# A change to a kernel

A Trainium2 kernel in Tile. Each change is traced through the code before it is run; then its result is given, and at the end why.

## The inputs

From the reference program:

~~~python
D_MODEL = 1024
BATCH = 1
SEQ = 512
DEPTH = 1
DEC_BATCH = 1
DEC_SEQ = 64
PAST_LEN = 512
CHUNK = 64
HEAD_DIM = 64
N_HEADS = D_MODEL // HEAD_DIM
RWKV_W = N_HEADS * HEAD_DIM
LORA_W = 64
LORA_A = 64
LORA_G = 128
SHIFT_W = 3 * RWKV_W + LORA_W + LORA_A + LORA_G
GMLP_W = D_MODEL
GMLP_CHUNK = 128
GMLP_GC = 128
GMLP_GROUPS = GMLP_W // GMLP_GC
IN_W = SHIFT_W + 2 * GMLP_W + 2 * D_MODEL
D_FF = -(-8 * D_MODEL // (3 * 256)) * 256
RMS_EPS = 1e-6
GN_EPS = 64e-5
LN_EPS = 1e-5
kernel_name = "rwkv7_gmlp_griffin_merge_stream_step"
_drawn_inputs = setup_inputs
def setup_inputs(seed: int = 0) -> dict:
    key = jax.random.key(seed)
    ks = jax.random.split(key, 32)
    nrm = lambda k, shape, s: jax.random.normal(k, shape, jnp.float32) * s
    L = DEPTH
    return {
        "x_prompt": nrm(ks[0], (BATCH, SEQ, D_MODEL), 1.0),
        "x_sample": nrm(ks[1], (DEC_BATCH, DEC_SEQ, D_MODEL), 1.0),
        "state_shift": nrm(ks[2], (L, DEC_BATCH, 1, SHIFT_W), 1.0),
        "state_wkv": nrm(ks[3], (L, DEC_BATCH, N_HEADS, HEAD_DIM, HEAD_DIM), 0.1),
        "g_pre_mix": 1.0 + nrm(ks[4], (L, D_MODEL), 0.05),
        "w_in": nrm(ks[5], (L, D_MODEL, IN_W), D_MODEL ** -0.5),
        "mu_shift": jax.random.uniform(ks[6], (L, SHIFT_W), jnp.float32),
        "w0": jax.random.uniform(ks[7], (L, RWKV_W), jnp.float32, -4.0, -0.5),
        "w_lora_w": nrm(ks[8], (L, LORA_W, RWKV_W), 0.5 * LORA_W ** -0.5),
        "a0": nrm(ks[9], (L, RWKV_W), 0.1),
        "w_lora_a": nrm(ks[10], (L, LORA_A, RWKV_W), 0.5 * LORA_A ** -0.5),
        "w_lora_g": nrm(ks[11], (L, LORA_G, RWKV_W), LORA_G ** -0.5),
        "k_k": 0.85 + nrm(ks[12], (L, RWKV_W), 0.05),
        "k_a": 1.0 + nrm(ks[13], (L, RWKV_W), 0.05),
        "r_k": nrm(ks[14], (L, N_HEADS, HEAD_DIM), 0.1),
        "gn_g": 1.0 + nrm(ks[15], (L, RWKV_W), 0.05),
        "gn_b": nrm(ks[16], (L, RWKV_W), 0.01),
        "ln_v_g": 1.0 + nrm(ks[17], (L, GMLP_W), 0.05),
        "ln_v_b": nrm(ks[18], (L, GMLP_W), 0.01),
        "w_spatial": nrm(ks[19], (L, GMLP_GROUPS, GMLP_CHUNK, GMLP_CHUNK), GMLP_CHUNK ** -0.5),
        "b_spatial": 1.0 + nrm(ks[20], (L, GMLP_GROUPS, GMLP_CHUNK), 0.05),
        "w_proj_a": nrm(ks[21], (L, RWKV_W, D_MODEL), RWKV_W ** -0.5),
        "w_proj_b": nrm(ks[22], (L, GMLP_W, D_MODEL), GMLP_W ** -0.5),
        "w_o": nrm(ks[23], (L, D_MODEL, D_MODEL), D_MODEL ** -0.5),
        "g_post_mix": 1.0 + nrm(ks[24], (L, D_MODEL), 0.05),
        "g_pre_ffn": 1.0 + nrm(ks[25], (L, D_MODEL), 0.05),
        "w_gate": nrm(ks[26], (L, D_MODEL, D_FF), D_MODEL ** -0.5),
        "w_up": nrm(ks[27], (L, D_MODEL, D_FF), D_MODEL ** -0.5),
        "w_down": nrm(ks[28], (L, D_FF, D_MODEL), D_FF ** -0.5),
        "g_post_ffn": 1.0 + nrm(ks[29], (L, D_MODEL), 0.05),
    }
def setup_inputs(seed=0):
    import zlib
    import numpy as np
    out = dict(_drawn_inputs(seed))
    spreads = {}
    factors = {'gn_g': 3.276, 'gn_b': 27.933, 'ln_v_b': 5.817, 'b_spatial': 2.839}
    for name, (base, spread) in spreads.items():
        noise = np.random.default_rng([zlib.crc32(name.encode()), seed]).standard_normal(out[name].shape)
        drawn = base * np.exp(spread * noise) if base else spread * noise
        out[name] = __import__('jax').numpy.asarray(drawn.astype(out[name].dtype))
    for name, factor in factors.items():
        out[name] = (out[name] * factor).astype(out[name].dtype)
    return out
~~~

## The kernel

This version passes the check below. Parts that the changes do not touch are left out, as marked.

~~~python
import numpy as np
import concourse.bass as bass
from concourse import mybir
F32 = mybir.dt.float32
F32R = mybir.dt.float32r
ACT = mybir.ActivationFunctionType
ALU = mybir.AluOpType
AX = mybir.AxisListType
PSUM = bass.MemoryType.PSUM
P = 128
D = 1024
TS = 64
TP = 512
T = TS + TP
HALF = T // 2
NH = 16
HD = 64
NPAIR = NH // 2
NCH = T // 64
# ... lines 20 to 22 left out
KD = D // P
# ... lines 24 to 28 left out
HPO = 3000
# ... lines 30 to 32 left out
OAE = (0, 0, 0, 0, 0, 0, 0, 0)
FILL = (1, 0, 2, 6, 3, 3, 1, 2)
LAT = {
    "z0": 5.4, "z": 0.85, "n2": 4.9, "n2t": 0.4, "am0": 3.7, "am": 1.6, "tb0": 3.5, "tb": 0.8, "tv0": 4.6, "tv": 1.3, "bo0": 3.5, "bo": 0.4,
    "last": 0.4, "ln": 3.5, "oa": 3.9, "oaj": 0.15, "z1": 18.0, "zz": 1.5, "rs": 2.15, "rb": 2.8, "f": 1.1, "f0": 1.0, "sq": 0.44,
    "M": 5.5, "U": 18.5, "m1": 1.8, "m2": 1.7, "mp": 3.3, "mu": 2.0, "d0": 2.2, "d": 0.5, "e0": 1.5, "e1": 0.4, "y0": 1.0,
# ... lines 39 to 46 stand in the diff
_n = 0
for _name, _w in (
    ("g_pre_mix", 8), ("mu", 26), ("w0", 8), ("a0", 8), ("k_k", 8), ("k_a", 8), ("r_k", 8),
    ("gn_g", 8), ("gn_b", 8), ("g_post_mix", 8), ("g_pre_ffn", 8), ("g_post_ffn", 8), ("shift", 26),
):
# ... lines 52 to 54 left out
SB = 16
# ... lines 56 to 70 left out
def host_layout(a):
# ... lines 72 to 77 left out
    w_in = a["w_in"][0]
# ... lines 79 to 84 left out
    cols = lambda v: np.asarray(v).reshape(-1, P).T
    parts = [a["g_pre_mix"], a["mu_shift"], a["w0"], a["a0"], a["k_k"], a["k_a"], a["r_k"], a["gn_g"], a["gn_b"],
# ... lines 87 to 106 left out
    st = lambda v: np.asarray(v).reshape(NH, HD, HD).transpose(0, 2, 1)[None, None]
# ... lines 108 to 112 left out
class Weave:
    def __init__(self):
        self.now = 0.0
        self.events = {}
        self.items, self.queue, self.cur = [], [], None
    def signal(self, *ev):
        self.events[ev] = self.now
# ... lines 120 to 140 left out
    def convert(self, i=0, **kw):
        if self.queue and not self.queue[i][2]:
            it, raw, _ = self.queue[i]
            self.queue[i][1:] = it[2](raw, **kw), True
    def begin(self):
        if not self.queue:
            return None
        it, w, _ = self.queue.pop(0)
# ... lines 149 to 152 left out
    def run(self, *streams):
        waits = {s: 0.0 for s in streams}
        while waits if streams else True:
            go, first = None, None
            for s in waits:
# ... lines 158 to 161 left out
                if t is not None:
                    first = t if first is None else min(first, t)
# ... lines 164 to 182 left out
            self.now = first
def layer(tc, I, O):
    from contextlib import ExitStack
    nc = tc.nc
    pe, dve, act, pool, sp = nc.tensor, nc.vector, nc.scalar, nc.gpsimd, nc.sync
    f = lambda t: t.bitcast(F32)
    def mk(name, **kw):
# ... lines 190 to 196 stand in the diff
    vec = cp.tile([P, NVEC], F32, name="vec")
    ident = cst[:, C_ID:C_ID + P]
    bones = cst[:, C_ONES:C_ONES + P]
    mask = cst[:, C_MASK:C_MASK + P]
    one = cst[:, C_ONE:C_ONE + 1]
# ... lines 202 to 214 stand in the diff
        for d in rhs.shape[1:]:
            n *= d
        rows = lhsT.shape[0]
        if rhs.dtype == F32R:
            clk.now += 0.011 + n / 2400
        elif rows == P:
            clk.now += max(n, P) / 600
        else:
            clk.now += max(n / 1200, 0.02)
        return pe.matmul(out, lhsT, rhs, **kw)
    def mtrans(out, in_, idn):
        clk.now += 0.1
        return pe.transpose(out, in_, idn)
# ... lines 228 to 231 left out
    def wsplit(rawc, pin=False, own=None):
        raw, cols = rawc
# ... lines 234 to 240 left out
    def wload(src):
        return wsplit(wraw(src))
    def wblock(wsrc, kts=KD):
        return [wload(wsrc[:, k * P:min(k + KD, kts) * P]) for k in range(0, kts, KD)]
    def ahead(todo):
        raws, done = [], {}
        def load():
            if todo:
                key, src, own = todo.pop(0)
                raws.append((key, wraw(src), own))
        def split_next(n=1):
            for _ in range(n):
                if raws:
                    key, raw, own = raws.pop(0)
                    done.setdefault(key, []).append(wsplit(raw, pin=True, own=own and own()))
# ... lines 256 to 274 stand in the diff
        if scale is None:
            act.activation(hi, src, ACT.Copy)
            eng.tensor_tensor(lo, src, f(hi), ALU.subtract)
        else:
            act.activation(hi, src, ACT.Copy, scale=scale)
            dve.scalar_tensor_tensor(lo, src, scale, f(hi), ALU.mult, ALU.subtract)
        return hi, lo
    GRP = [(0, 64)] + [(64 + 128 * n, 128) for n in range(4)]
    def rstd_cols(out, m, sq, starts, s=None, more=None):
        s = ps1("rs") if s is None else s
        n = len(starts)
        for j, t0 in enumerate(starts):
            mmul(s[:, j:j + 1], sq[:, t0:t0 + P], one, start=True, stop=more is None)
            if more is not None:
                mmul(s[:, j:j + 1], more[:, t0:t0 + P], one, start=False, stop=True)
            clk.now += 0.1
        dve.tensor_scalar(m[:, 0:n], s[:, 0:n], 1.0 / D, RMS_EPS, ALU.mult, ALU.add)
        pool.tensor_tensor(out[:, 0:n], m[:, 0:n], mhalf[:, 0:n], ALU.pow)
# ... lines 293 to 302 left out
    EV = [{"hp": p_} for p_ in range(NPAIR)]
    lat = lambda n, p_: LAT.get(f"{n}@{p_}", LAT[n])
    R = {}
    def until(*ev):
        while ev not in clk.events:
            yield True
    def item(need, srcs, body):
# ... lines 310 to 343 stand in the diff
                    for i, (xx, w) in enumerate(((hh, hi), (hl, hi), (hh, lo))):
                        mmul(dst, xx[k][:, t0:t0 + n], w[:, wsl], start=k == 0 and i == 0, stop=k == KD - 1 and i == 2)
                    yield
                yield from until("vn")
                act.activation(R["vn"][j][0:n, qd * 256:(qd + 1) * 256], dst, ACT.Copy)
            clk.signal("gv", qd)
        return item(("A", NPAIR - 1), [I["w_gv"][qd, i] for i in range(2)], body)
    fillers = [(b, j, dst) for b, dst in ((BLK_GA, d_ga), (BLK_GB, d_gb), (BLK_U, d_u)) for j in range(8)]
    for _ in range(F0):
        clk.items.append(spill(*fillers.pop(0)))
    for p_ in range(NPAIR):
        for nm, b in (("k", BLK_K), ("r", BLK_R), ("v", BLK_V)):
            if p_ > 0 or nm == "v":
                clk.items.append(shift_block(nm, b, p_))
        for _ in range(FILL[p_]):
# ... lines 359 to 381 stand in the diff
    act.dma_start(vec, I["vec"])
    x, uh, ul, wf = [], [], [], []
    for k in range(KD):
        t = xp.tile([P, T], F32, name=f"x{k}")
        sp.dma_start(t, I["xT"][:, k, :])
        x.append(t)
# ... lines 388 to 392 left out
    omm = cp.tile([P, 26], F32, name="omm")
    pool.tensor_scalar(omm, VS("mu", 26), -1.0, 1.0, ALU.mult, ALU.add)
    first = cp.tile([P, 26, 2], F32, name="first")
    pool.memset(first, 0.0)
    pool.tensor_tensor(first[:, :, 0], VS("mu", 26), VS("shift", 26), ALU.mult)
# ... lines 398 to 409 left out
    for rows in (slice(0, 64), slice(64, 128)):
        pool.tensor_copy(eye[rows], ident[rows, rows])
    shc = cp.tile([P, 26, 2], F32, name="shc")
# ... lines 413 to 416 left out
    pf = [[ps1("pfw")[:, 0:HALF] for _ in range(2)], [ps1("pfw")[:, 0:HALF], ps1c("pfg")[:, 0:HALF]]]
    sqs = xp.tile([P, T], F32, name="xss")
    for k in range(KD):
        if k == 0:
            act.activation(sqs, x[k], ACT.Square)
            continue
        q = xp.tile([P, T], F32, tag="xsq", bufs=4, name="xsq")
        act.activation(q, x[k], ACT.Square)
        dve.tensor_tensor(sqs, sqs, q, ALU.add)
    r0m = xp.tile([P, 5], F32, name="r0m")
# ... lines 427 to 457 stand in the diff
    dar = lp.tile([P, T], F32R, name="dar")
    act.activation(dwr[0:64], tw[0:64], ACT.Copy)
# ... lines 460 to 466 stand in the diff
    dgh, dgl = split(lp, tg, "dg")
    hh, hl = [], []
    for k in range(KD):
        t = xp.tile([P, T], F32, tag="xsq", bufs=4, name="xn")
        dve.scalar_tensor_tensor(t, x[k], V("g_pre_mix", k), rs0, ALU.mult, ALU.mult)
        a, b = split(hp, t, f"h{k}", eng=(dve, pool)[k % 2])
        hh.append(a)
        hl.append(b)
    x_es.close()
    r2_es, rp2 = mk("rwkv2", side="right")
    r_es, rp = mk("rwkv", side="right")
    e_es, ep = mk("elem")
    fixed = lambda name, *shape: rp.tile([P, *shape], F32, name=name)
    IV = fixed("IV", 10, 64)
# ... lines 481 to 491 stand in the diff
        sp.dma_start(raw, I["w_lora"][hp_].rearrange("p a b -> p (a b)"))
        return raw
    def lora_w(raw, pin=True):
        parts = []
        keep = tc.keep_in_program_order if pin else lambda ins: ins
# ... lines 497 to 503 left out
    def elementwise(E):
        hp_ = E["hp"]
# ... lines 506 to 511 left out
        for dst, w0, xx, b0 in ((sgf, 0, dwr, 0), (ta, 128, dar, 8)):
# ... lines 513 to 518 left out
        act.activation(sgf, sgf, ACT.Identity, scale=0.5, bias=chalf)
        L = ep.tile([P, NCH, 64], F32, tag="L", name="L")
# ... lines 521 to 526 left out
        act.activation(EN, L, ACT.Exp, scale=CDEC)
# ... lines 528 to 530 left out
        q2 = ep.tile([P, T], F32, tag="L", name="q2")
        act.activation(q2, k, ACT.Square, scale=V("k_k", hp_))
        aq = ep.tile([P, T], F32, tag="aq", name="aq")
        act.activation(aq, ta, ACT.Identity, scale=nkk[:, hp_:hp_ + 1], bias=nkk[:, hp_:hp_ + 1])
        act.activation(ta, ta, ACT.Identity, scale=hka[:, hp_:hp_ + 1], bias=omka[:, hp_:hp_ + 1])
        pool.tensor_tensor(aq, aq, k, ALU.mult)
        if hp_ + 1 < NPAIR:
            lraw = lora_raw(hp_ + 1)
# ... lines 539 to 546 stand in the diff
        dve.reciprocal(rn, rn)
        rmul = ep.tile([P, 5, 2, P], F32, tag="rmul", name="rmul")
        pool.tensor_tensor(rmul.rearrange("p j h t -> p (j h) t"), mask.unsqueeze(1).broadcast_to([P, 10, P]), rn.unsqueeze(2).broadcast_to([P, 10, P]), ALU.mult)
        km = ta
        pool.tensor_tensor(km, ta, k, ALU.mult)
# ... lines 552 to 556 left out
        if hp_ > 1:
            yield (("chain", hp_ - 2), 0.0)
        AR = rp.tile([P, 2, T], F32, tag="AR", bufs=2, name="AR")
        BK = ep.tile([P, 2, T], F32, tag="BK", name="BK")
        by_chunk = lambda t: t.rearrange("p (c t) -> p c t", t=64)
        dve.scalar_tensor_tensor(by_chunk(AR[:, 0, :]), k3, V("k_k", hp_), EL[:, :, 0:64], ALU.mult, ALU.mult)
        dve.tensor_tensor(by_chunk(BK[:, 0, :]), aq3, EN, ALU.mult)
# ... lines 564 to 596 stand in the diff
            pool.tensor_tensor(by_chunk(BK[:, x, :]), by_chunk(BK[:, x, :]), EL[:, :, 64:65].broadcast_to([P, NCH, 64]), ALU.mult)
        clk.signal("A", hp_)
        if hp_ > 0:
# ... lines 600 to 616 stand in the diff
            yield LAT["tb"]
        pool.tensor_tensor(by_chunk(AR[:, 0, :]), eye.unsqueeze(1).broadcast_to([P, NCH, 64]), eC.unsqueeze(2).broadcast_to([P, NCH, 64]), ALU.mult)
        clk.signal("tb", hp_)
        if hp_ + 1 < NPAIR:
            lora[hp_ + 1] = lora_w(lraw)
        yield (("v", hp_), lat("tv0", hp_))
        v = E["v"]
# ... lines 624 to 631 left out
        WV = rp.tile([P, 10, HD], F32, tag="WV", name="WV")
        pw = [ps1("wv").rearrange("p (u v) -> p u v", v=HD) for _ in range(2)]
        for c, j, half_ in PLACES:
# ... lines 635 to 638 left out
        E.update(AR=AR, AK=AK, WV=WV, S0=S0)
# ... lines 640 to 649 left out
        for hs in HS:
# ... lines 651 to 657 left out
    def inverse(E):
        hp_, AB, di = E["hp"], E["AB"], d_inv[E["hp"]]
# ... lines 660 to 681 left out
        U = AB.rearrange("p j h t -> p (j h) t")
# ... lines 683 to 686 left out
        pp = ps1("m1")[:, 0:10 * SB].rearrange("p (c t) -> p c t", t=SB)
# ... lines 688 to 690 left out
        act.activation(PT, pp, ACT.Copy, scale=low)
        yield lat("m2", hp_)
        pp = ps1("m2")[:, 0:10 * SB].rearrange("p (c t) -> p c t", t=SB)
# ... lines 694 to 701 left out
        pp = ps1("mp")[:, 0:320].rearrange("p (c t) -> p c t", t=32)
# ... lines 703 to 705 left out
        for _, a1 in blocks:
            act.activation(PT[a1:a1 + 32], pp[a1:a1 + 32], ACT.Copy)
        yield lat("mu", hp_)
        pp = ps1("mu")[:, 0:320].rearrange("p (c t) -> p c t", t=32)
        for u in range(10):
            for _, a1 in blocks:
                mmul(pp[a1:a1 + 32, u], IV[a1:a1 + 32, u, 32:64], PT[a1:a1 + 32, u, :], start=True, stop=True)
        for _, a1 in blocks:
# ... lines 714 to 783 stand in the diff
                dve.tensor_tensor(dst, pc[:, i], add(c), ALU.add)
                if last:
                    sp.dma_start((O["wkv_s"] if c == 0 else O["wkv_p"])[hp_], dst)
            yield LAT["S"]
# ... lines 788 to 796 stand in the diff
    def finish(E):
        hp_, y = E["hp"], E["Y"]
        lh, ll = E["lg"]
        y3 = y.rearrange("p j (h v) -> p (j h) v", v=HD)
        m = rp2.tile([P, 10], F32, tag="gm", name="gm")
        mb = m.unsqueeze(2).broadcast_to([P, 10, HD])
        dve.tensor_reduce(m, y3, AX.X, ALU.add)
        dve.tensor_scalar(m, m, 1.0 / HD, None, ALU.mult)
        dve.tensor_tensor(y3, y3, mb, ALU.subtract)
        q = rp2.tile([P, 10, HD], F32, tag="gq", name="gq")
        act.activation(q, y3, ACT.Square)
        yield LAT["gn1"]
        dve.tensor_reduce(m, q, AX.X, ALU.add)
        dve.tensor_scalar(m, m, 1.0 / HD, GN_EPS, ALU.mult, ALU.add)
        pool.tensor_tensor(m, m, mhalf, ALU.pow)
        yield LAT["gn2"] + (LAT["last"] if hp_ == NPAIR - 1 else 0.0)
# ... lines 813 to 824 stand in the diff
        for hs in HS:
            ps = ps1("g")
            for n, (w, xx) in enumerate(((lh, dgh), (lh, dgl), (ll, dgh))):
                mmul(ps[:, 0:HALF], w, xx[:, hs], start=n == 0, stop=n == 2)
            dve.tensor_tensor(o[:, hs], o[:, hs], ps[:, 0:HALF], ALU.mult)
            yield 0.0
        sp.dma_start(d_oa[hp_], o)
# ... lines 832 to 835 left out
        for p_ in range(NPAIR):
# ... lines 837 to 850 left out
        for p_ in range(NPAIR):
# ... lines 852 to 854 left out
        for p_ in range(NPAIR):
# ... lines 856 to 858 left out
        for p_ in range(NPAIR):
# ... lines 860 to 905 left out
        for vn, (_, n) in zip(R["vn"], GRP):
# ... lines 907 to 927 left out
    def gate_in(src, tag="gin"):
# ... lines 929 to 965 left out
    last_w = lambda k0: lambda: [R["op"].tile([P, min(KD, NFF - k0) * P], F32R, name=f"w{k0}{n}") for n in "hl"]
    todo += [(("w_down", j), I["w_down"][j][:, k0 * P:min(k0 + KD, NFF) * P], last_w(k0) if j == 6 else None) for j in range(8) for k0 in range(0, NFF, KD)]
    psh = lambda name: psum.tile([P, 512], F32, tag="h", bufs=6, name=name)[:, 0:HALF]
    def whole(name, wb, xs, kts, step=None, ps=None, ks=None):
        ps = [psh(name) for _ in range(2)] if ps is None else ps
        for k in range(kts) if ks is None else ks:
            while len(xs[0]) <= k:
# ... lines 973 to 979 stand in the diff
        dst = psum.tile([P, 512], F32, tag="h", bufs=6, name=name)[:, 0:(cut, T - cut)[h]]
        for k in range(kts):
            while not ready(k):
# ... lines 983 to 989 stand in the diff
        wb = lambda j: ws.setdefault((name, j), [])
        for j in range(8 - nlast):
            ps = yield from whole("po", wb(j), xs, kts, lambda: step(j, 0))
            for h in range(2):
                evac(j, ps[h], HS[h])
# ... lines 995 to 1000 left out
    CUT = 320
    ENDS = ((0, 128, 192), (320, 448))
    def square_sum(q, acc, src, first, hs, eng=dve):
# ... lines 1004 to 1012 left out
        rstd_cols(r, m, acc, starts, more=more)
        yield LAT["rb"]
        b = ps1("rb")
        for j, t0 in enumerate(starts):
# ... lines 1017 to 1025 left out
    def norm1(h):
        hs = HS[h]
# ... lines 1028 to 1045 left out
        hs = HS[h]
# ... lines 1047 to 1054 left out
    def swiglu(j, pgu, ts, pin=False):
# ... lines 1056 to 1059 left out
        for h, (pg, _) in pgu.items():
# ... lines 1061 to 1065 left out
        for h, (_, pu) in pgu.items():
# ... lines 1067 to 1097 left out
        hs = (slice(0, CUT), slice(CUT, T))[h]
# ... lines 1099 to 1102 left out
        for j0, j1, eng in ((0, 2, pool), (2, 4, pool), (4, 6, dve), (6, 8, dve)):
# ... lines 1104 to 1107 left out
    def behind(ws, split_next):
# ... lines 1109 to 1111 left out
        ps_es, psum = mk("ps2", space=PSUM)
# ... lines 1113 to 1147 left out
        for j in range(8):
            if j < 3:
                xt.append(slot(4 + j))
            elif j < 5:
                xt.append(R["mp"].tile([P, D], F32, tag=("bias", "wsT")[j - 3], bufs=1, name="xt"))
            elif j < 7:
                xt.append(mixed("xt", bufs=2))
            else:
                xt.append(R["fp"].tile([P, T], F32, name="xt"))
# ... lines 1157 to 1160 left out
        for j in range(NF):
            for x, n in zip(ds, "hl"):
                x.append(R["dp0"].tile([P, T], F32R, name=f"d{j}{n}"))
# ... lines 1164 to 1193 left out
        R["xw"] = op.tile([P, 8, T], F32, name="xw")
        for j in range(8):
            sp.dma_start(R["xw"][:, j, :], d_x1[j])
        yield from normed_product("pd", ws, "w_down", lambda j, h: split_next(1 - h), ds, NFF, 2, evac3, CUT)
    def behind_split(started):
        ws, load, split_next = started
        split_next()
        load()
        return ws, split_next
# ... lines 1203 to 1210 stand in the diff
                ln_all(), norm3(0), norm3(1))
    R["o"].close()
    R["d0"].close()
    R["d"].close()
    w_es.close()
    c_es.close()
    ps_es.close()
def kernel(**inputs):
# ... lines 1219 to 1223 left out
    I = {k[3:]: nc.dram_tensor(k, v.shape, mybir.dt.from_np(v.dtype), kind="ExternalInput").ap() for k, v in arrays.items()}
# ... lines 1225 to 1229 left out
~~~

## The check

Each version is built for the chip and then run in the instruction-level simulator with its race detector on. The run must end, and the outputs must be finite and agree with the reference within bounds. A version can fail by a data race, a semaphore race, a deadlock, NaN or inf, wrong values, a read of memory that it has not written, or a refusal by the build. The simulator fills memory that was never written with NaN and refuses most reads of bytes that still belong to an earlier tile. Tile gives a tile its slot at its first write; tiles of one tag take their slots in the order in which the code first writes them, while other ready work may be reordered; a deadlock over slots is found when the kernel is built. The race detector takes semaphore waits and drains, with what follows from them, as order. Queue order serves between TensorE's matmuls and transposes, except in the row-tile case below; on another engine it does not order a compute instruction's write after an earlier compute instruction's read, whatever the distance. It also counts as data races, when nothing orders them, two engines on one PSUM bank and 32-partition quadrant, reads included; two matmuls from different row tiles of one tiling mode into one bank and quadrant; and two Pool instructions in which different Q7 cores both read or both write the same 16 partitions, the cores being counted from each operand's start partition. A wait on an engine's compute instruction covers its earlier compute instructions. Most reads of SBUF or PSUM bytes last written under another tensor's name are refused, padding included.

## Change 1, to the kernel above

~~~diff
--- before.py
+++ after.py
@@ -39,8 +39,6 @@
     "ch0": 3.0, "S": 1.6, "y": 0.5, "gn1": 4.0, "gn2": 6.0, "to": 3.5, "to1": 0.45, "g": 1.8,
     "am0@0": 6.4, "am0@1": 5.6, "n2@0": 1.4, "tb0@1": 2.9, "M@0": 3.4,
 }
-OFF = 224
-ZOFF = 448
 BLK_R, BLK_K, BLK_V, BLK_DW, BLK_DG = 0, 8, 16, 24, 25
 BLK_U, BLK_GV, BLK_GA, BLK_GB = 26, 34, 42, 50
 VEC = {}
@@ -190,7 +188,7 @@
         es = ExitStack()
         return es, es.enter_context(tc.tile_pool(name=name, bufs=1, **kw))
     ps_es, psum = mk("ps", space=PSUM)
-    nb = {"d": 2, "a": 3}
+    nb = {"a": 4}
     c_es, cp = mk("const")
     w_es, wp = mk("weights")
     cst = cp.tile([P, C_X0], F32, name="cst")
@@ -202,13 +200,10 @@
     low = cst[:, C_LOW:C_LOW + 1]
     V = lambda n, j=0: vec[:, VEC[n] + j:VEC[n] + j + 1]
     VS = lambda n, k: vec[:, VEC[n]:VEC[n] + k]
-    ps2 = lambda name: psum.tile([P, 1024], F32, tag="d", bufs=nb["d"], name=name)
+    psd = lambda name: psum.tile([P, 512], F32, tag="d", bufs=3, name=name)
     ps1 = lambda name: psum.tile([P, 512], F32, tag="a", bufs=nb["a"], name=name)
     ps1c = lambda name: psum.tile([P, 512], F32, tag="pc", bufs=1, name=name)
-    flat = lambda ps: ps[:, OFF:OFF + T]
-    zflat = lambda ps: ps[:, ZOFF:ZOFF + T]
     HS = (slice(0, HALF), slice(HALF, T))
-    HALVES = ((OFF, OFF + HALF, 0, HALF), (512, 512 + HALF, HALF, T))
     clk = Weave()
     def mmul(out, lhsT, rhs, **kw):
         n = 1
@@ -256,19 +251,12 @@
                     load()
         load()
         return done, load, split_next
-    def mm(ps, wb, xh, xl, k, kts, halves=(0, 1), outs=None, cut=HALF):
+    def mm(outs, wb, xh, xl, k, kts, halves=(0, 1), cut=HALF):
         hi, lo = wb[k // KD]
         ws = slice((k % KD) * P, (k % KD + 1) * P)
         for n, (w, x) in enumerate(((hi, xh), (hi, xl), (lo, xh))):
             for h in halves:
-                o0, o1, _, _ = HALVES[h]
-                dst = ps[:, o0:o1] if outs is None else outs[h]
-                mmul(dst, w[:, ws], x[k][:, h * cut:(cut, T)[h]], start=k == 0 and n == 0, stop=k == kts - 1 and n == 2)
-    def dense(ps, wsrc, xh, xl, kts=KD):
-        for k0 in range(0, kts, KD):
-            wb = wload(wsrc[:, k0 * P:min(k0 + KD, kts) * P])
-            for k in range(k0, min(k0 + KD, kts)):
-                mm(ps, {k0 // KD: wb}, xh, xl, k, kts)
+                mmul(outs[h], w[:, ws], x[k][:, h * cut:(cut, T)[h]], start=k == 0 and n == 0, stop=k == kts - 1 and n == 2)
     def split(p, src, name, scale=None, eng=dve):
         hi = p.tile([P, T], F32R, tag=name + "h", bufs=1, name=name + "h")
         lo = p.tile([P, T], F32R, tag=name + "l", bufs=1, name=name + "l")
@@ -310,34 +298,44 @@
         return (need, lambda: [wraw(src) for src in srcs], lambda raws, pin=True: [wsplit(r, pin=pin) for r in raws], body)
     def project(blk, done, need=None, after=None):
         def body(ws):
-            ps = ps2("pj")
-            for k in range(KD):
-                for h in range(2):
-                    mm(ps, ws, hh, hl, k, KD, halves=(h,))
+            held = []
+            for h in range(2):
+                ps = psd("pj")[:, 0:HALF]
+                for k in range(KD):
+                    mm({h: ps}, ws, hh, hl, k, KD, halves=(h,))
                     yield
-            while after is not None and after not in clk.events:
-                yield True
-            done(ps)
+                held.append((h, ps))
+                while h == 1 and after is not None and after not in clk.events:
+                    yield True
+                while held and (after is None or after in clk.events):
+                    done(*held.pop(0))
         return item(need, [I["w_in"][blk]], body)
     def shift_block(name, base, p_):
-        def done(ps):
-            EV[p_][name] = shifted(base + p_, name, ps=ps)
-            clk.signal(name, p_)
+        take = []
+        def done(h, ps):
+            if h == 0:
+                take.append(Shifted(base + p_, name))
+            EV[p_][name] = take[0](h, ps)
+            if h == 1:
+                clk.signal(name, p_)
         after = ("elem", p_ - 1) if p_ > 0 else None
         return project(base + p_, done, need=("A", p_ - 1) if p_ > 0 else None, after=after)
     def spill(base, j, dst, need=None):
-        def done(ps):
-            st = wp.tile([P, T], F32, tag="st", bufs=2, name="st")
+        st = []
+        def done(h, ps):
+            if h == 0:
+                st.append(wp.tile([P, T], F32, tag="st", bufs=2, name="st"))
             if base != BLK_U:
-                act.activation(st, flat(ps), ACT.Tanh, scale=0.5)
+                act.activation(st[0][:, HS[h]], ps, ACT.Tanh, scale=0.5)
             else:
-                act.activation(st, flat(ps), ACT.Copy)
-            sp.dma_start(dst[j], st)
+                act.activation(st[0][:, HS[h]], ps, ACT.Copy)
+            if h == 1:
+                sp.dma_start(dst[j], st[0])
         return project(base + j, done, need)
     def gv_quarter(qd):
         def body(ws):
             for j, (t0, n) in enumerate(GRP):
-                dst = ps2("gv")[0:n, 0:256]
+                dst = psd("gv")[0:n, 0:256]
                 for k in range(KD):
                     hi, lo = ws[k // 4]
                     wsl = slice((k % 4) * 256, (k % 4) * 256 + 256)
@@ -359,23 +357,27 @@
             clk.items.append(spill(*fillers.pop(0)))
     clk.items += [gv_quarter(qd) for qd in range(4)]
     clk.items += [spill(*x_, need=("chain", NPAIR - 1)) for x_ in fillers]
-    def shifted(blk, tag, pieces=None, ps=None, tp=None):
-        tp = ep if tp is None else tp
-        o = tp.tile([P, T], F32, tag=tag, name=tag)
-        q = tp.tile([P, T + 1], F32, tag="q", name="q")
-        if pieces is None:
-            src = flat(ps)
-            act.activation(shc[:, blk, :], ps[:, OFF + TS - 1:OFF + T:T - TS], ACT.Copy)
-        else:
-            src = o
-            for ps, hs in pieces:
+    class Shifted:
+        def __init__(self, blk, tag, tp=None, scale=False):
+            self.blk, self.tag, self.tp, self.scale = blk, tag, tp, scale
+        def __call__(self, h, ps):
+            blk, hs = self.blk, HS[h]
+            if h == 0:
+                tp = ep if self.tp is None else self.tp
+                self.o = tp.tile([P, T], F32, tag=self.tag, name=self.tag)
+                self.q = tp.tile([P, T + 1], F32, tag="q", name="q")
+            o, q = self.o, self.q
+            if self.scale:
                 dve.tensor_tensor(o[:, hs], ps, rs0[:, hs], ALU.mult)
-            act.activation(shc[:, blk, :], o[:, TS - 1:T:T - TS], ACT.Copy)
-        act.activation(q[:, 1:T + 1], src, ACT.Copy, scale=V("mu", blk))
-        act.activation(q[:, 0:TS + 1:TS], first[:, blk, :], ACT.Copy)
-        with tc.high_priority(HPO):
-            dve.scalar_tensor_tensor(o, src, omm[:, blk:blk + 1], q[:, 0:T], ALU.mult, ALU.add)
-        return o
+                ps = o[:, hs]
+            e = (TS, HALF)[h]
+            act.activation(shc[:, blk, h:h + 1], ps[:, e - 1:e], ACT.Copy)
+            act.activation(q[:, hs.start + 1:hs.stop + 1], ps, ACT.Copy, scale=V("mu", blk))
+            if h == 0:
+                act.activation(q[:, 0:TS + 1:TS], first[:, blk, :], ACT.Copy)
+            with tc.high_priority(HPO):
+                dve.scalar_tensor_tensor(o[:, hs], ps, omm[:, blk:blk + 1], q[:, hs], ALU.mult, ALU.add)
+            return o
     h_es, hp = mk("hpool", side="right")
     l_es, lp = mk("lora", side="right")
     x_es, xp = mk("xpool")
@@ -427,31 +429,39 @@
     r0 = xp.tile([P, 5], F32, name="r0")
     rs0 = cp.tile([P, T], F32, name="rs0")
     with tc.manual_schedule(engines={mybir.EngineType.PE}):
-        rb = ps2("rb")
-        pk = ps2("pk")
+        pk = [psd("pk")[:, 0:HALF]]
+        rb = [psd("rb"), ps1("rb")]
         for i, k in [(i, k) for i in range(2) for k in range(4)] + [(i, k) for k in range(4, KD) for i in range(2)]:
             if (i, k) == (0, KD - 1):
                 with tc.high_priority():
-                    rstd_cols(r0, r0m, sqs, [t0 for t0, _ in GRP], rb)
-            mm(None, wf[i], uh, ul, k, KD, outs=pf[i])
-        for k in range(1):
-            mm(pk, wf[2], uh, ul, k, KD)
+                    rstd_cols(r0, r0m, sqs, [t0 for t0, _ in GRP], rb[0])
+            mm(pf[i], wf[i], uh, ul, k, KD)
+        for k in range(2):
+            mm(pk, wf[2], uh, ul, k, KD, halves=(0,))
         with tc.high_priority():
             for j, (t0, n) in enumerate(GRP):
-                pe.matmul(rb[:, ZOFF + t0:ZOFF + t0 + n], r0[0:n, j:j + 1].broadcast_to([n, P]), ident[0:n, 0:n], start=True, stop=True)
-            act.activation(rs0, zflat(rb), ACT.Copy)
-        for k in range(1, KD):
-            mm(pk, wf[2], uh, ul, k, KD)
+                dst = rb[0][:, 64 + t0:64 + t0 + n] if j < 3 else rb[1][:, (j - 3) * P:(j - 2) * P]
+                pe.matmul(dst, r0[0:n, j:j + 1].broadcast_to([n, P]), ident[0:n, 0:n], start=True, stop=True)
+            act.activation(rs0[:, 0:320], rb[0][:, 64:384], ACT.Copy)
+            act.activation(rs0[:, 320:T], rb[1][:, 0:T - 320], ACT.Copy)
         kr = []
-        for ps in (pk, None):
-            if ps is None:
-                ps = ps2("pr")
-                dense(ps, I["w_in"][BLK_R], uh, ul)
+        for h in range(4):
+            if h == 2:
+                wr = wblock(I["w_in"][BLK_R])
+            if h == 0:
+                kr.append(wp.tile([P, T], F32, tag="st", bufs=2, name="st"))
+                ps, w = pk, wf[2]
+            else:
+                ps, w = [psd("pk")[:, 0:HALF]] * 2, wf[2] if h < 2 else wr
+            if h == 2:
+                kr.append(wp.tile([P, T], F32, tag="st", bufs=2, name="st"))
+            for k in range(2 if h == 0 else 0, KD):
+                mm(ps, w, uh, ul, k, KD, halves=(h % 2,))
+            if h == 3:
                 clk.prepare()
-            st = wp.tile([P, T], F32, tag="st", bufs=2, name="st")
-            act.activation(st, flat(ps), ACT.Copy)
-            kr.append(st)
-    xw = shifted(BLK_DW, "r", list(zip(pf[0], HS)), tp=xp)
+            act.activation(kr[-1][:, HS[h % 2]], ps[0], ACT.Copy)
+    take = Shifted(BLK_DW, "r", xp, True)
+    xw = [take(h, pf[0][h]) for h in range(2)][1]
     tw = xp.tile([P, T], F32, name="tw")
     act.activation(tw[0:64], xw[0:64], ACT.Tanh)
     dwr = lp.tile([P, T], F32R, name="dwr")
@@ -460,7 +470,8 @@
     dve.tensor_tensor(dwr[64:128], tw[0:64], f(dwr[0:64]), ALU.subtract)
     act.activation(dar[64:128], xw[64:128], ACT.Copy)
     dve.tensor_tensor(dar[0:64], xw[64:128], f(dar[64:128]), ALU.subtract)
-    xg = shifted(BLK_DG, "v", list(zip(pf[1], HS)), tp=xp)
+    take = Shifted(BLK_DG, "v", xp, True)
+    xg = [take(h, pf[1][h]) for h in range(2)][1]
     tg = xp.tile([P, T], F32, name="tg")
     act.activation(tg, xg, ACT.Tanh, scale=0.5)
     dve.tensor_scalar(tg, tg, 0.5, 0.5, ALU.mult, ALU.add)
@@ -481,11 +492,14 @@
     IT = fixed("IT", 10, 64)
     pool.memset(IV, 0.0)
     S = fixed("S", NCH + 1, HD)
-    pool.memset(S[:, 1, :], 0.0)
-    START = [min(j * P, T - P) for j in range(5)]
-    PLACES = [(START[j] // 64 + half_, j, half_) for j in range(5) for half_ in range(2)]
+    TD = fixed("TD", NCH, P)
+    pool.memset(TD, 0.0)
+    START, START2 = [min(j * P, T - P) for j in range(5)], [0, 128, 192, 320, 448]
+    PLACES, PLACES2 = [[(st[j] // 64 + half_, j, half_) for j in range(5) for half_ in range(2)] for st in (START, START2)]
     CHUNKS = [(c, j, half_) for c, j, half_ in PLACES if (j, half_) != (4, 0)]
     PLACE = {c: (j, half_) for c, j, half_ in CHUNKS}
+    PLACE2 = {c: (j, half_) for c, j, half_ in PLACES2 if (j, half_) != (2, 0)}
+    CROSS = [(c, c // 4) for i in range(4) for c in ((i, 4 + i) if i % 2 == 0 else (4 + i, i))] + [(8, 2)]
     HR = (slice(0, 64), slice(64, 128))
     def lora_raw(hp_):
         raw = lp.tile([P, 3 * P], F32, tag="lraw", bufs=1, name="lraw")
@@ -539,8 +553,7 @@
         yield (("k", hp_), lat("n2", hp_))
         s = ps1("n2")[:, 0:10].rearrange("p (j h) -> p j h", h=2)
         for j in range(5):
-            t0 = min(j * P, T - P)
-            mmul(s[:, j, :], q2[:, t0:t0 + P], bones[:, 0:P:64], start=True, stop=True)
+            mmul(s[:, j, :], q2[:, START2[j]:START2[j] + P], bones[:, 0:P:64], start=True, stop=True)
         clk.now += LAT["n2t"]
         rn = rp.tile([P, 10], F32, tag="rn", bufs=2, name="rn")
         dve.tensor_scalar(rn, s.rearrange("p j h -> p (j h)"), 1e-24, None, ALU.max)
@@ -564,33 +577,39 @@
         dve.tensor_tensor(by_chunk(BK[:, 1, :]), km3, EN, ALU.mult)
         dve.tensor_tensor(by_chunk(AR[:, 1, :]), r3, EL[:, :, 1:65], ALU.mult)
         yield lat("am0", hp_)
-        AB = rp.tile([P, 5, 2, P], F32, tag="AB", bufs=2, name="AB")
+        AB = rp.tile([P, 5, 2, 192], F32, tag="AB", bufs=2, name="AB")
         AK = rp.tile([P, 5, 2, P], F32, tag="AK", bufs=2, name="AK")
-        mul = (rmul, mask.unsqueeze(1).broadcast_to([P, 4, P]))
+        E["AB"] = AB
+        maskb = mask.unsqueeze(1).broadcast_to([P, 4, P])
         inner = lambda pm, rows_, rows, x, c: mmul(pm[rows_].rearrange("p (a t) -> p a t", t=64), BK[rows, x, c * 64:(c + 1) * 64], AR[rows, :, c * 64:(c + 1) * 64], start=True, stop=True)
-        for x, dst in enumerate((AB, AK)):
-            pm = [ps1("am").rearrange("p (j t) -> p j t", t=P) for _ in range(2)]
-            for c, j, half_ in PLACES[:8]:
-                for h, rows in enumerate(HR):
-                    inner(pm[h][:, j], HR[half_], rows, x, c)
-            for h in range(2):
-                dve.tensor_tensor(dst[:, 0:4, h, :], pm[h], rmul[:, 0:4, h, :] if x == 0 else mul[1], ALU.mult)
-            yield LAT["am"]
-        pm = [ps1("am").rearrange("p (j t) -> p j t", t=P) for _ in range(2)]
-        for c, j, half_ in PLACES[8:]:
+        banks = lambda: [ps1("am").rearrange("p (j t) -> p j t", t=P) for _ in range(2)]
+        pm = banks()
+        for c, j, half_ in PLACES2[:8]:
+            for h, rows in enumerate(HR):
+                inner(pm[h][:, j], HR[half_], rows, 0, c)
+        pn = banks()
+        for c, j, half_ in PLACES2[8:]:
             for x in range(2):
                 for h, rows in enumerate(HR):
-                    inner(pm[h][:, x], HR[half_], rows, x, c)
+                    inner(pn[h][:, x], HR[half_], rows, x, c)
         for h in range(2):
-            dve.tensor_tensor(AB[:, 4, h, :], pm[h][:, 0], rmul[:, 4, h, :], ALU.mult)
-        E["AB"] = AB
+            dve.tensor_tensor(AB[:, 0:4, h, 0:P], pm[h], rmul[:, 0:4, h, :], ALU.mult)
+        for h in range(2):
+            dve.tensor_tensor(AB[:, 4, h, 0:P], pn[h][:, 0], rmul[:, 4, h, :], ALU.mult)
         di = d_inv[hp_]
         for h in range(2):
             for b in range(64 // SB):
                 r0_ = 64 * h + SB * b
                 sp.dma_start(di[0, h, b].rearrange("u s t -> s u t"), AB[r0_:r0_ + SB].rearrange("p j h t -> p (j h) t")[:, :, SB * b:SB * b + SB])
         for h in range(2):
-            dve.tensor_tensor(AK[:, 4, h, :], pm[h][:, 1], mask, ALU.mult)
+            dve.tensor_tensor(AK[:, 4, h, :], pn[h][:, 1], mask, ALU.mult)
+        yield LAT["am"]
+        pm = banks()
+        for c, j, half_ in PLACES[:8]:
+            for h, rows in enumerate(HR):
+                inner(pm[h][:, j], HR[half_], rows, 1, c)
+        for h in range(2):
+            dve.tensor_tensor(AK[:, 0:4, h, :], pm[h], maskb, ALU.mult)
         eC = rp.tile([P, NCH], F32, tag="eC", bufs=2, name="eC")
         pool.tensor_copy(eC.unsqueeze(2), EL[:, :, 64:65])
         for x in range(2):
@@ -600,17 +619,18 @@
             yield (("wide", hp_ - 1), 0.0)
         yield lat("tb0", hp_)
         by_token = lambda n: rp.tile([P, 5, P], F32, tag=n, name=n)
-        At, Bt, Kt, Vt = [by_token(n) for n in ("At", "Bt", "Kt", "Vt")]
-        E.update(At=At, Bt=Bt, Kt=Kt, Vt=Vt)
+        At, Kt, Vt = [by_token(n) for n in ("At", "Kt", "Vt")]
+        E.update(At=At, Kt=Kt, Vt=Vt)
         rest = ps1("tr").rearrange("p (j v) -> p j v", v=P)
-        for i, (dst, src) in enumerate(((Bt, BK[:, 0, :]), (At, AR[:, 0, :]), (Kt, BK[:, 1, :]))):
+        for i, (dst, src) in enumerate(((AB, BK[:, 0, :]), (At, AR[:, 0, :]), (Kt, BK[:, 1, :]))):
             pt = ps1("tb").rearrange("p (j v) -> p j v", v=P)
             for j in range(5):
-                mtrans(pt[:, j] if j < 4 else rest[:, i], src[:, START[j]:START[j] + P], ident)
+                t0 = (START, START2)[i == 0][j]
+                mtrans(pt[:, j] if j < 4 else rest[:, i], src[:, t0:t0 + P], ident)
             if i == 0:
-                by_head = lambda t: t.rearrange("p j (h v) -> p (j h) v", v=HD)
                 for j0, j1, ps in ((0, 4, pt), (4, 5, rest[:, 0:1])):
-                    dve.tensor_tensor(by_head(dst[:, j0:j1]), by_head(ps), rn[:, 2 * j0:2 * j1].unsqueeze(2).broadcast_to([P, 2 * (j1 - j0), HD]), ALU.mult)
+                    u = slice(2 * j0, 2 * j1)
+                    dve.tensor_tensor(dst.rearrange("p j h t -> p (j h) t")[:, u, P:], ps.rearrange("p j (h v) -> p (j h) v", v=HD), rn[:, u].unsqueeze(2).broadcast_to([P, 2 * (j1 - j0), HD]), ALU.mult)
             else:
                 act.activation(dst[:, 0:4], pt, ACT.Copy)
                 act.activation(dst[:, 4], rest[:, i], ACT.Copy)
@@ -714,70 +734,69 @@
             act.activation(IT[a1:a1 + 32, :, 0:32], pp[a1:a1 + 32], ACT.Copy)
         yield (("tb", hp_), 0.0)
         yield lat("d0", hp_)
-        Bt, At, Kt, Vt, AR, AK, WV = (E[n] for n in ("Bt", "At", "Kt", "Vt", "AR", "AK", "WV"))
-        Bu = Bt.rearrange("p j (h v) -> p (j h) v", v=HD)
-        for u0, u1 in ((0, 4), (4, 8), (8, 10)):
-            pp = ps1("d").rearrange("p (u t) -> p u t", t=P)
-            for u in range(u0, u1):
-                for rows in HR:
-                    mmul(pp[rows, u - u0, 0:64], IT[rows, u, :], Bu[rows, u, :], start=True, stop=True)
-                for rows in HR:
-                    mmul(pp[rows, u - u0, 64:P], IT[rows, u, :], U[rows, u, 64:P], start=True, stop=True)
-            act.activation(U[:, u0:u1], pp[:, 0:u1 - u0], ACT.Copy)
-            yield LAT["d"]
-        yield LAT["e0"]
+        At, Kt, Vt, AR, AK, WV = (E[n] for n in ("At", "Kt", "Vt", "AR", "AK", "WV"))
+        pp = [ps1("d").rearrange("p (u t) -> p u t", t=P) for _ in range(3)]
+        for c, b in CROSS:
+            (j2, half2), (j, half_) = PLACE2[c], PLACE[c]
+            for h in range(2):
+                mmul(pp[b][HR[half_], 2 * (j % 2) + h], IT[HR[half2], 2 * j2 + h, :], AB[HR[half2], j2, h, 64:192], start=True, stop=True)
+        for b, rows, j0, j1 in ((0, slice(0, P), 0, 2), (1, slice(0, P), 2, 4), (2, HR[1], 4, 5)):
+            act.activation(AB[rows, j0:j1, :, 0:P].rearrange("p j h t -> p (j h) t"), pp[b][rows, 0:2 * (j1 - j0)], ACT.Copy)
+        yield (("values", hp_), LAT["e0"])
+        if hp_ > 0:
+            yield (("chain", hp_ - 1), 0.0)
         pe_ = [ps1("e").rearrange("p (j a t) -> p j a t", a=2, t=64) for _ in range(2)]
-        by_place = AR.rearrange("p a (c t) -> p c a t", t=64)
-        step = lambda ps, j, half_, h: mmul(ps[HR[h]].rearrange("p a t -> p (a t)"), At[HR[half_], j, HR[h]], AB[HR[half_], j, h, :], start=True, stop=True)
+        pq = [ps1("c") for _ in range(2)]
+        step = lambda ps, j, half_, h, **kw: mmul(ps[HR[h]].rearrange("p a t -> p (a t)"), At[HR[half_], j, HR[h]], AB[HR[half_], j, h, 0:P], stop=True, **kw)
         for j in range(4):
             for half_ in range(2):
                 for h in range(2):
-                    step(pe_[half_][:, j], j, half_, h)
+                    step(pe_[half_][:, j], j, half_, h, start=True)
+        for n in range(2):
+            for c, j, half_ in CHUNKS:
+                for h in range(2):
+                    w, x = (Kt[HR[half_], j, HR[h]], Vt[HR[half_], j, HR[h]]) if n == 0 else (AB[HR[half_], j, h, 64:P], WV[HR[half_], 2 * j + h, :])
+                    mmul(pq[half_][HR[h], j * HD:(j + 1) * HD], w, x, start=n == 0 and j == 0, stop=n == 1, skip_group_check=True)
+        pe8 = pq[1][:, 5 * HD:5 * HD + P].rearrange("p (j a t) -> p j a t", a=2, t=64)
+        for h in range(2):
+            step(pe8[:, 0], 4, 1, h, start=False, skip_group_check=True)
+        E["C"] = C = rp.tile([P, 2, 5, HD], F32, tag="C", name="C")
+        by_place = AR.rearrange("p a (c t) -> p c a t", t=64)
+        parts = [(pe_[0], slice(0, 8, 2)), (pe_[1], slice(1, 8, 2)), (pe8, slice(8, 9))]
+        for ps, cs in parts:
+            for rows in HR:
+                dve.tensor_tensor(TD[rows, cs, rows], ps[rows, :, 1, :], by_place[rows, cs, 0, :], ALU.add)
         for half_ in range(2):
-            dst = by_place[:, half_:8:2]
-            dve.tensor_tensor(dst, pe_[half_], dst, ALU.add)
-        yield (("values", hp_), 0.0)
-        yield LAT["e1"]
-        if hp_ > 0:
-            yield (("chain", hp_ - 1), 0.0)
-        E["C"] = C = rp.tile([P, 2, 5, HD], F32, tag="C", name="C")
-        pq = [ps1("c")[:, 0:320].rearrange("p (j v) -> p j v", v=HD) for _ in range(2)]
-        for n in range(2):
-            for i, (c, j, half_) in enumerate(CHUNKS):
-                for h in range(2):
-                    w, x = (Kt[HR[half_], j, HR[h]], Vt[HR[half_], j, HR[h]]) if n == 0 else (AB[HR[half_], j, h, 0:64], WV[HR[half_], 2 * j + h, :])
-                    mmul(pq[half_][HR[h], j], w, x, start=n == 0 and j == 0, stop=n == 1, skip_group_check=True)
-        for half_ in range(2):
-            act.activation(C[:, half_, 0:4 + half_], pq[half_][:, 0:4 + half_], ACT.Copy)
-        pe8 = ps1("e").rearrange("p (j a t) -> p j a t", a=2, t=64)
-        for h in range(2):
-            step(pe8[:, 0], 4, 1, h)
-        dve.tensor_tensor(by_place[:, 8:9], pe8[:, 0:1], by_place[:, 8:9], ALU.add)
+            n = 4 + half_
+            act.activation(C[:, half_, 0:n], pq[half_][:, 0:n * HD].rearrange("p (j v) -> p j v", v=HD), ACT.Copy)
+        for ps, cs in parts:
+            dve.tensor_tensor(by_place[:, cs, 1, :], ps[:, :, 0, :], by_place[:, cs, 1, :], ALU.add)
         clk.signal("inv", hp_)
         yield LAT["y0"]
         Y = rp2.tile([P, 5, P], F32, tag="Y", bufs=2, name="Y")
-        for j0, j1 in ((0, 4), (4, 5)):
-            py = ps1("y").rearrange("p (u v) -> p u v", v=HD)
-            for n in range(2):
-                for c, j, half_ in PLACES[2 * j0:2 * j1]:
-                    for h in range(2):
-                        rows, u = HR[half_], 2 * j + h
-                        w, x = (AK[rows, j, h, 64:P], Vt[rows, j, HR[h]]) if n == 0 else (AB[rows, j, h, 64:P], WV[rows, u, :])
-                        mmul(py[rows, u - 2 * j0], w, x, start=n == 0 and (j, h) == (j0, 0), stop=n == 1, skip_group_check=True)
-            act.activation(Y[:, j0:j1].rearrange("p j (h v) -> p (j h) v", v=HD), py[:, 0:2 * (j1 - j0)], ACT.Copy)
-            yield LAT["d"]
+        py = [ps1("y").rearrange("p (u v) -> p u v", v=HD) for _ in range(3)]
+        order = [x for c, _ in CROSS for x in ([(c, *PLACE2[c])] + ([(3, 2, 0)] if c == 3 else []))]
+        for n in range(2):
+            begun = set()
+            for c, j2, half2 in order:
+                b, (j, half_) = j2 // 2, PLACE[c]
+                rows = HR[half_]
+                for h in range(2):
+                    w, x = (AK[rows, j, h, 64:P], Vt[rows, j, HR[h]]) if n == 0 else (AB[rows, j, h, 0:64], WV[rows, 2 * j + h, :])
+                    mmul(py[b][HR[half2], 2 * (j2 % 2) + h], w, x, start=n == 0 and (b, half2) not in begun, stop=n == 1, skip_group_check=True)
+                    begun.add((b, half2))
+        for b, j0, j1 in ((0, 0, 2), (1, 2, 4), (2, 4, 5)):
+            act.activation(Y[:, j0:j1].rearrange("p j (h v) -> p (j h) v", v=HD), py[b][:, 0:2 * (j1 - j0)], ACT.Copy)
         E["Y"] = Y
         clk.signal("wide", hp_)
     def chain(E):
         AR, C, S0, hp_ = (E[n] for n in ("AR", "C", "S0", "hp"))
         add = lambda c: C[:, PLACE[c][1], PLACE[c][0], :]
         state = lambda c: S0 if c == 0 else add(1) if c == 2 else S[:, c, :]
-        cols = lambda c: slice(c * 64, (c + 1) * 64)
         for n, cs in enumerate([(2, 0)] + [(c,) for c in range(3, NCH)]):
             pc = ps1c("pc").rearrange("p (i v) -> p i v", v=HD)
             for i, c in enumerate(cs):
-                for rows in HR:
-                    mmul(pc[rows, i], AR[rows, 0, cols(c)], state(c)[rows], start=i == 0, stop=True, skip_group_check=True)
+                mmul(pc[:, i], TD[:, c, :], state(c), start=True, stop=True)
             for i, c in enumerate(cs):
                 last = c in (0, NCH - 1)
                 dst = rp.tile([P, HD], F32, tag="So", bufs=2, name="So") if last else S[:, c + 1, :]
@@ -788,9 +807,9 @@
         yield (("wide", hp_), LAT["y"])
         Y = E["Y"]
         py = [ps1("py")[:, 0:320].rearrange("p (j v) -> p j v", v=HD) for _ in range(2)]
-        for c, j, half_ in PLACES:
+        for c, j, half_ in PLACES2:
             for h, rows in enumerate(HR):
-                mmul(py[h][HR[half_], j], AR[rows, 1, cols(c)], state(c)[rows], start=True, stop=True, skip_group_check=True)
+                mmul(py[h][HR[half_], j], AR[rows, 1, c * 64:(c + 1) * 64], state(c)[rows], start=True, stop=True, skip_group_check=True)
         for h in range(2):
             dve.tensor_tensor(Y[:, :, HR[h]], py[h], Y[:, :, HR[h]], ALU.add)
         clk.signal("chain", hp_)
@@ -813,12 +832,11 @@
         dve.tensor_tensor(y3, y3, mb, ALU.mult)
         yield LAT["to"]
         o = rp2.tile([P, 5 * P], F32, tag="gq", name="oo")[:, 0:T]
-        for j0, j1 in ((0, 4), (4, 5)):
+        for js, t0, t1 in (((0, 2, 1, 3), 0, START2[4]), ((4,), START2[4], T)):
             pt = ps1("to")
-            for j in range(j0, j1):
-                mtrans(pt[:, (j - j0) * P:(j - j0 + 1) * P], y[:, j, :], ident)
-            ts = slice(j0 * P, min(j1 * P, T))
-            act.activation(o[:, ts], pt[:, P * (j1 - j0) - ts.stop + ts.start:P * (j1 - j0)], ACT.Identity, scale=V("gn_g", hp_), bias=V("gn_b", hp_))
+            for j in js:
+                mtrans(pt[:, START2[j] - t0:START2[j] - t0 + P], y[:, j, :], ident)
+            act.activation(o[:, t0:t1], pt[:, 0:t1 - t0], ACT.Identity, scale=V("gn_g", hp_), bias=V("gn_b", hp_))
             yield LAT["to1"]
         dve.tensor_tensor(o, o, E["bonus"], ALU.add)
         yield LAT["g"]
@@ -973,7 +991,7 @@
                 yield True
             if step is not None and k % KD == 0:
                 step()
-            mm(None, wb, xs[0], xs[1], k, kts, outs=ps)
+            mm(ps, wb, xs[0], xs[1], k, kts)
             yield
         return ps
     def half_product(name, wb, xs, kts, h, step=None, ready=lambda k: True, cut=HALF):
@@ -983,7 +1001,7 @@
                 yield True
             if step is not None and k % KD == 0:
                 step()
-            mm(None, wb, xs[0], xs[1], k, kts, halves=(h,), outs={h: dst}, cut=cut)
+            mm({h: dst}, wb, xs[0], xs[1], k, kts, halves=(h,), cut=cut)
             yield
         return dst
     def normed_product(ev, ws, name, step, xs, kts, nlast, evac, cut=HALF):
@@ -1203,8 +1221,9 @@
     clk.items.append((("chain", NPAIR - 1), lambda: ahead(todo), behind_split, lambda started: behind(*started)))
     with tc.manual_schedule(engines={mybir.EngineType.PE}):
         lora = {0: lora_w(lora_raw(0), pin=False)}
-        EV[0]["k"] = shifted(BLK_K, "k", [(kr[0], slice(0, T))])
-        EV[0]["r"] = shifted(BLK_R, "r", [(kr[1], slice(0, T))])
+        for nm, b, x_ in (("k", BLK_K, kr[0]), ("r", BLK_R, kr[1])):
+            take = Shifted(b, nm, scale=True)
+            EV[0][nm] = [take(h, x_[:, HS[h]]) for h in range(2)][1]
         clk.signal("k", 0)
         clk.signal("r", 0)
         clk.run(chain_all(), fin_all(), inv_all(), elem_all(), norm1(0), norm1(1), norm2(0), norm2(1), hidden(), oa_all(), ob_all(),
~~~

### Trace

1. Hunks in order.
 - Constants: `OFF`, `ZOFF` go.
 - PSUM: `nb = {"a": 4}`; tag "d" becomes 3 one-bank tiles; `flat`, `zflat`, `HALVES` go.
 - `mm` takes `outs`; `dense` goes.
 - `project`, `shift_block`, `spill`, `gv_quarter`: one bank per 288-column half.
 - `Shifted` replaces `shifted`: tiles "k/r/v", "q", `shc`.
 - Prologue: `pk`, `rb`, `kr`, `rs0`.
 - Fixed tiles: `TD` and its memset come, `memset(S[:, 1, :])` goes; `START2`, `PLACES2`, `PLACE2`, `CROSS` come.
 - `elementwise`: `AB` grows to 192 columns, `Bt` goes, and `AB`, `rn` use START2.
 - `inverse`: `pp`, `pe_`, `pq`, `pe8`, `TD`, `py`.
 - `chain`: reads `TD`; `py` by `PLACES2`.
 - `finish`: transposes by `START2`.
 - Tail: call forms of `mm` and `Shifted`.

2. PSUM space. Before: 2·2 + 3 + 1 = 8 banks. After: 3 + 4 + 1 = 8. The Trainium skill gives eight 2 KiB banks per partition, and HALF = 288 fp32 is 1152 bytes. Fits.

3. Prologue slots. Tag "a": `pfw` three times, then `rb[1]`, four in all. Tag "d": `rb[0]` is written first (statistics at i=0, k=7), then `pk`, then h=1's tile; h=2's tile takes the slot freed by the `rs0` copy. Columns of `rb[0]`: 64–128, 128–256, 256–384 for t0 = 0, 64, 192; `rb[1]`: 0–128, 128–256. The copies take 64:384 and 0:256, filling `rs0` 0:320 and 320:576. `pk` begins with k = 0, 1 and continues `range(2, KD)`: no k is missed or repeated. Closed.

4. `project`. With the event missing, h=0 is held, h=1 fills a second slot, and both are evicted after the wait. At most 2 of 3 slots are held by one item. Closed.

5. `Shifted`. h=0 writes q[1:289], then q[0] and q[64], and reads q[0:288]. h=1 writes q[289:577] and reads q[288:576]. Is q[288] written? Yes, by h=0's first write. `shc` takes token 63, then local 287, which is token 575. Closed.

6. Layouts. START = 0, 128, 256, 384, 448; START2 = 0, 128, 192, 320, 448. PLACE: 4→(2,0), 5→(2,1), 6→(3,0), 7→(3,1), 8→(4,1). PLACE2: 3→(1,1), 4→(2,1), 5→(3,0), 6→(3,1), 7→(4,0), 8→(4,1). CROSS runs 0, 4, 5, 1, 2, 6, 7, 3, 8.

7. Do different row tiles meet in one bank and quadrant in `pp`? Bank 0: output half 0 gets chunks 0 and 2 (row half 0), half 1 gets 1 and 3 (row half 1). Bank 1: half 0 gets 4 and 6 (row half 1), half 1 gets 5 and 7 (row half 0). Bank 2: only 8. One row tile each; the clash that the Trainium skill says the hardware does not arbitrate is avoided. The copies fill all of banks 0 and 1, and of bank 2 only `HR[1]`, exactly what was written.

8. `AB` contents. Matmul columns 64:192 are [R, Bt], so after the copy 0:64 is R and 64:128 is Bt. `step` yields a=0 R and a=1 Bt; TD takes index 1 plus AR's plane 0, and AR's plane 1 takes index 0. `pq` uses 64:P, `py` uses 0:64. Consistent. `rn`, `rmul` and the Bt transposes all use START2; `AK` stays in START, and group 4 starts at 448 in both.

9. `pq`/`pe8`. Bank half_ holds only row half half_. Start flags fall on j=0, once for each `HR[h]`. `pe8` sits at columns 320:448, past the 320 used, with start=False after the bits were cleared, so it overwrites. Legal. `pe_` plus `pq` is 4 "a" slots; is `rest` held meanwhile by the other stream? Elementwise hp waits on ("wide", hp-1) before `rest`, and inverse hp waits on ("tb", hp). No overlap.

10. Inverse's `py`. Bank 0 halves: 0, 2 from row 0; 1, 3 from row 1. Bank 1 half 0: 5 and the duplicate 3, both from row half 1; half 1: 4, 6 from row half 0. Bank 2: 7, 8 from row half 1. `begun` starts each (bank, half) once at n=0. The duplicate fills (2,0), so the Y copy reads only written elements.

11. `TD`. The memset zeroes the off-diagonal blocks, and the DVE adds fill `TD[rows, cs, rows]` for cs = 0,2,4,6; 1,3,5,7; 8. The matmul over 128 rows then equals two 64-row products. The rewrite for the next pair follows the wait on ("chain", hp-1). Closed.

12. `S`. Who writes each slice that `state` returns? `state = lambda c: S0 if c == 0 else add(1) if c == 2 else S[:, c, :]`. The recurrence loop runs cs = (2, 0), (3,), … (8,). c=0 and c=8 write `So`; c = 2..7 write `S[:, 3]` to `S[:, 8]`. Nothing there writes `S[:, 1]`, and the loop never runs c=1.

13. Is `S[:, 1]` read? The output loop `for c, j, half_ in PLACES2` has c=1 as its second trip (0,1). It issues `mmul(py[h][HR[half_], j], AR[rows, 1, 64:128], state(1)[rows], ...)`, and state(1) is `S[:, 1, :]`: the zero state before the first prompt chunk. The only printed writer was the removed `pool.memset(S[:, 1, :], 0.0)`; the new memset covers `TD`, a separate tile. No printed line replaces it. Some elementwise lines are left out; they are unchanged by the diff. So for pair 0, 64 fp32 per partition are read as a matmul operand without ever being written.

14. What do those bytes hold? `rp` opens after `x_es.close()`, so they are either never-written NaN or bytes of an earlier tile. The addresses cannot be formed from the printed lines. In both cases the read is of memory this tile never wrote; if it were let through, NaN or the earlier tile's values would enter `Y` through `dve.tensor_tensor(Y[:, :, HR[h]], py[h], ...)`.

15. `finish`. Transposes at 0, 192, 128, 320 in a 448-column bank; the overlap 192:256 is chunk 3 both times, with equal values and in PE order. Tail 448:576. Closed.

16. SBUF: `AB` +5120, `TD` +4608, `Bt` −2560, net +7168 bytes per partition; the total cannot be formed.

17. Weighing. The layouts, row tiles and slots hold. The missing zero of `S[:, 1, :]` is met on every schedule in the first pair's chain, at c=1. The forecast is a refused or uninitialised read there; plain NaN downstream is the nearest alternative label.

Verdict before the run: it reads memory that it has not written, or goes out of bounds (chance of passing: 4 in 100).

### Result

The version read memory that it had not written, or went out of bounds.

~~~text
RuntimeError: Attempt to read data for sbuf tensor S_564 (id: 114) accessed memory that's potentially conflicting with
  - u4l_172 (line 262, 
~~~

## Trying a fix

Steps 12 to 14 found this fault: the refused read is of tensor `S_564`, the tile `S`, whose `S[:, 1, :]` lost its memset. `u4l_172` (line 262, the `lo` tile in `split`) is the earlier tile whose bytes lie there; the message is cut after it. The zero must be written again.

~~~diff
--- before.py
+++ after.py
@@ -493,4 +493,5 @@
     pool.memset(IV, 0.0)
     S = fixed("S", NCH + 1, HD)
+    pool.memset(S[:, 1, :], 0.0)
     TD = fixed("TD", NCH, P)
     pool.memset(TD, 0.0)
~~~

The restored memset writes the 64 columns that `state(1)` returns before the first pair's output loop reads them, and nothing later overwrites them, so all pairs see zero. It adds no tile and no space. The risk is a second fault in later code that the refusal hid: a race in the new `TD`, `AB` or `py` orders, or wrong values. The trace's checks of layouts, row tiles and slots speak against one. Chance of passing: 83 in 100.

The patched version passed the check.

The run confirms that the zero fill of `S[:, 1, :]` was what was missing: the rest of the change passes with it, though no hunk was tested alone and the patched version was not run on a chip. The patch cures the fault by giving `state(1)` its value again. It adds no order among the other tiles and gives up only the removal of that one memset.

## Why change 1 failed

The rule comes from the stated check: most reads of bytes last written under another tensor's name are refused. Before the change `pool.memset(S[:, 1, :], 0.0)` gave the slice its bytes under the name of `S`. The new `pool.memset(TD, 0.0)` fills another tile. The message does not name the reading instruction; the c = 1 matmul of the output loop is the likely one.

On a chip the matmul would multiply leftover bytes, likely the low part of a split activation, into chunk 1's output, so results would be wrong (not run).

The trace in hindsight. Steps 12 and 13 decided it, and both hold. The result settles step 14's open choice: the bytes belonged to an earlier tile and were not never-written NaN. Step 1 is wrong on `gv_quarter`: it takes one bank per token group, 256 columns wide, not one per 288-column half; this does not touch the fault. Recounted: net growth 5120 + 4608 − 2560 = 7168 bytes, and banks 3 + 4 + 1 = 8. The patched version builds and passes, so the SBUF total that step 16 could not form fits. Step 13 noted left-out elementwise lines; the refused read bears out that none of them supplied the zeros in time. Step 9 argued the `rest` slot from printed waits; the patched version built without a deadlock. The trace named no second fault, and none showed.

To carry over. When an edit removes an initialising write, list every slice that the tile's readers still use, here `state(1)` in the output loop, and find for each a write under that tile's name that comes before the read.
